# A change to a kernel

A Trainium2 kernel in raw Bass. Each change is traced through the code before it is run; then its result is given, and at the end why.

## The inputs

From the reference program:

~~~python
D_MODEL = 1024
BATCH = 1
SEQ = 256
DEPTH = 2
PLE_DIM = 256
MIX_WIDTH = D_MODEL
RET_HEAD_DIM = 128
RET_HEADS = (MIX_WIDTH // 2) // RET_HEAD_DIM
RET_WIDTH = RET_HEADS * RET_HEAD_DIM
MOBA_HEAD_DIM = 128
MOBA_HEADS = (MIX_WIDTH - RET_WIDTH) // MOBA_HEAD_DIM
MOBA_WIDTH = MOBA_HEADS * MOBA_HEAD_DIM
SPLIT_SIZES = [RET_WIDTH] * 4 + [MOBA_WIDTH] * 4
IN_WIDTH = sum(SPLIT_SIZES)
RET_CHUNK = 128
MOBA_BLOCK = 256
MOBA_TOPK = 3
MOBA_Q_CHUNK = 64
N_BUCKETS = 32
MAX_DISTANCE = 2048
ROPE_THETA = 10000.0
EPS = 1e-6
NEG_INF = -1e30
N_EVEN = (DEPTH + 1) // 2
N_ODD = DEPTH // 2
N_VRES = max(N_EVEN - 1, 0)
MIX_HALF = D_MODEL // 2
RW_WIDTH = MIX_HALF
RW_HEAD_DIM = 64
RW_HEADS = RW_WIDTH // RW_HEAD_DIM
RW_DECAY_RANK = 64
RW_ICLR_RANK = 64
RW_GATE_RANK = 128
RW_VRES_RANK = 32
RW_SHIFT_COLS = 3 * RW_WIDTH + RW_DECAY_RANK + RW_ICLR_RANK + RW_GATE_RANK
RW_LN_EPS = 64e-5
POOL_WIDTH = MIX_HALF
POOL_WINDOWS = (2, 4, 8, 16)
POOL_GROUPS = len(POOL_WINDOWS)
def setup_inputs(seed=0):
    out = dict(first_inputs(seed))
    for name, value in second_inputs(seed + 1).items():
        if name != "x":
            out[name + "_2"] = value
    return out
def setup_inputs(seed=0):
    import zlib
    import numpy as np
    out = dict(_drawn_inputs(seed))
    spreads = {}
    factors = {'ret_norm_g': 3.928,
     'q_norm_g': 8.0,
     'k_norm_g': 8.0,
     'ple_norm_g': 3.144,
     'norm_mix_g_2': 4.44,
     'norm_ffn_g_2': 4.589,
     'rw_w2_2': 5.876,
     'rw_a0_2': 5.714,
     'rw_k_k_2': 53.288,
     'rw_k_a_2': 4.792,
     'rw_ln_g_2': 59.417,
     'rw_ln_b_2': 8.0,
     'pool_scale_2': 7.602,
     'da_q_norm_2': 44.338,
     'da_k_norm_2': 21.554,
     'da_lam_q1_2': 3.786,
     'da_lam_k1_2': 4.448,
     'da_lam_q2_2': 4.761,
     'da_lam_k2_2': 3.936,
     'da_subln_2': 64.0,
     's5_a_re_2': 64.0,
     's5_a_im_2': 64.0,
     's5_log_step_2': 64.0,
     's5_b_re_2': 64.0,
     's5_b_im_2': 64.0,
     's5_c_re_2': 64.0,
     's5_c_im_2': 64.0,
     'moe_b_group_2': 8.0,
     'moe_b_expert_2': 8.0}
    for name, (base, spread) in spreads.items():
        noise = np.random.default_rng([zlib.crc32(name.encode()), seed]).standard_normal(out[name].shape)
        drawn = base * np.exp(spread * noise) if base else spread * noise
        out[name] = jnp.asarray(drawn.astype(out[name].dtype))
    for name, factor in factors.items():
        out[name] = (out[name] * factor).astype(out[name].dtype)
    return out
~~~

## The kernel

This version passes the check below. Parts that the changes do not touch are left out, as marked.

~~~python
from contextlib import ExitStack
import numpy as np
import concourse.bass as bass
from concourse import mybir
P = 128
S = 256
TT = S // P
D = 1024
KT = D // P
HALF = 512
HT = HALF // P
DEPTH = 2
PLE = 256
RH = 4
# ... lines 15 to 38 left out
EXTRA_AT = SPLIT_AT + 2048
# ... lines 40 to 52 left out
def shape_constants():
# ... lines 54 to 65 left out
    half = 64
    inv = (10000.0 ** (-np.arange(half, dtype=np.float32) / half)).astype(np.float32)
    ang = t.astype(np.float32)[None, :] * np.tile(inv, 2)[:, None]
    first["cos"] = np.cos(ang)
    first["sin"] = np.sin(ang) * np.where(p < half, 1.0, -1.0)[:, None]
    lg = np.log1p(-np.power(2.0, -5.0 - np.arange(RH)))
    dec = np.zeros((P, RH, 3 * P))
    for h in range(RH):
# ... lines 74 to 87 left out
    for g, win in enumerate((2, 4, 8, 16)):
# ... lines 89 to 111 left out
    where, at = {}, 0
# ... lines 113 to 116 left out
def ring_chunks():
    out = []
    for l in range(DEPTH):
        out += [("w_in", l, c * 512, c * 512 + 512, KT) for c in IN_ORDER]
        out += [("w_out", l, c * 512, c * 512 + 512, KT) for c in range(2)]
        out += [("w_ple", l, 0, D, 2)]
        out += [("w_ple_gate", l, c * 512, c * 512 + 512, KT) for c in range(2)]
    out += [("even_w_in", 0, c0, c1, KT) for c0, c1 in ((1536, 1792), (512, 1024), (0, 512), (1024, 1536), (1792, 2304))]
    out += [("even_w_out", 0, c * 512, c * 512 + 512, KT) for c in range(2)]
    out += [("odd_w_in", 0, c * 512, c * 512 + 512, KT) for c in (3, 0, 1, 2)]
    out += [("s5_w_glu", 0, 0, HALF, HT)]
    out += [("odd_w_out", 0, c * 512, c * 512 + 512, KT) for c in range(2)]
# ... lines 129 to 131 left out
        self.sem, self.n = nc.alloc_semaphore(name), 0
# ... lines 133 to 140 left out
class Program:
    def __init__(self, nc, A, out, wheres, ctx):
# ... lines 143 to 148 left out
        self.hT = sb("hT", [P, KT, S])
        self.mix = sb("mix", [P, SW])
        self.mixn = self.mix[:, 0:TT * D].rearrange("p (a d) -> p a d", a=TT)
        self.mixT = self.mix[:, TT * D:].rearrange("p (k t) -> p k t", k=KT)
# ... lines 153 to 158 left out
        self.banks = ctx.enter_context(nc.psum_tensor("banks", [P, 8 * 512], F32))
        self.ps = [self.banks[:, b * 512:(b + 1) * 512] for b in range(8)]
# ... lines 161 to 176 left out
        self.extra = [[self.arena[:, EXTRA_AT:EXTRA_AT + SW]], [self.arena[:, EXTRA_AT + SW:EXTRA_AT + 2 * SW]],
                      [self.mix[:, :]],
                      [self.hT[:, :, :].rearrange("p k t -> p (k t)"), self.arena[:, SPLIT_AT:SPLIT_AT + 2048]]]
# ... lines 180 to 182 left out
    def sem(self, name):
        self.phase_sems.append(self.nc.alloc_semaphore(name))
        return self.phase_sems[-1]
# ... lines 186 to 190 left out
        at, n = self.where_res[k]
        return self.res[:, at:at + n]
    def take(self, n):
        at = self.at
# ... lines 195 to 209 left out
        at = self.slot(i)
# ... lines 211 to 216 left out
def stage_norm(g, name, gain, s_gain=None):
# ... lines 218 to 229 left out
    def dve(eng):
# ... lines 231 to 238 left out
        for b in range(4):
            eng.wait_ge(s_tr, b + 1)
            dst = g.hT[:, 2 * b:2 * b + 2, :]
# ... lines 242 to 262 left out
        ins = pe.matmul(bank, lhsT[:, k, tt * P:(tt + 1) * P], w[:, k, n], start=(k == 0), stop=(k == k_all - 1))
# ... lines 264 to 266 left out
        self.sem, self.base = sem, base
    def __call__(self, n):
        return self.sem, self.base + n
class TileNorm:
    def __init__(self, g, sems, bases, at, gain, banks):
        self.g, self.gain, self.banks = g, gain, banks
# ... lines 273 to 279 left out
    def sems(g, name):
        return [g.sem(f"{name}_{k}") for k in ("squares", "eps", "root", "xs", "transposed", "hT")]
    def squares(self, act, tt, ch, place=None):
        half = slice(ch * HALF, (ch + 1) * HALF)
        j = 2 * tt + (ch if place is None else place)
        act.activation(self.g.xs[:, tt, half], self.g.x[:, tt, half], ACT.Square,
# ... lines 286 to 313 left out
    def evacuate(self, dve, tt):
        for b in range(2):
            dve.wait_ge(*self.s_tr(2 * tt + b + 1))
            dst = self.g.hT[:, 4 * b:4 * b + 4, tt * P:(tt + 1) * P]
# ... lines 318 to 325 left out
class FirstSems:
    PER_LAYER = (("prj", "projected", 22), ("ev", "evacuated", 4), ("pc", "p1_copied", 2), ("c11", "c11_out", 2),
                 ("cd", "combined", 12), ("sl", "combined_used", 6), ("ts", "weight_sums", 6), ("t3", "third_weight_sums", 3), ("t4", "fourth_weight_sums", 3),
                 ("as_", "input_sums", 8), ("u", "x_sums", 10), ("rot", "rotated", 4), ("mean", "qk_mean", 2),
                 ("root", "qk_root", 2), ("qkn", "qk_normed", 2), ("qkt", "qk_transposed", 4), ("qkT", "qkT", 4),
                 ("s", "ret_scores", 4), ("sT", "ret_decayed", 4), ("o", "ret_out", 4), ("oe", "ret_out_copied", 2),
                 ("var", "ret_var", 1), ("std", "ret_std", 1), ("ms", "moba_scores", 4), ("mb", "moba_biased", 4),
# ... lines 333 to 337 left out
    def layers(g):
        at = [FirstSems() for _ in range(DEPTH)]
        sems = {k: g.sem("first_" + name) for k, name, _ in FirstSems.PER_LAYER}
        for l, q in enumerate(at):
            (q.prj, q.ev, q.pc, q.c11, q.cd, q.sl, q.ts, q.t3, q.t4, q.as_, q.u, q.rot, q.mean, q.root, q.qkn, q.qkt, q.qkT, q.s, q.sT, q.o, q.oe, q.var, q.std, q.ms, q.mb,
# ... lines 343 to 345 left out
def first_layers(g):
    nc, A, ps = g.nc, g.A, g.ps
# ... lines 348 to 351 left out
    g.at = 0
    bias = g.take(RH * 3 * P)
    table = g.take(4)
    gcol = [None] + [g.take(KT) for _ in range(DEPTH)]
# ... lines 356 to 365 left out
    sT = [g.take(3 * P) for _ in range(RH)]
    assert g.at <= g.arena_size - n_first
    pb = sT
    pbT = [rqk_flat[:, h * 3 * P:(h + 1) * 3 * P] for h in range(RH)]
# ... lines 370 to 375 left out
    x_first = g.mix[:, 0:KT + KT * S]
    first_g = x_first[:, 0:KT]
    first_x = x_first[:, KT:].rearrange("p (k t) -> p k t", k=KT)
    mqk, mqkT = g.xs, g.mixT
    S1, S2, S3, S4 = (g.xs[:, i // 2, (i % 2) * HALF:(i % 2 + 1) * HALF].rearrange("p (k t) -> p k t", k=HT) for i in range(4))
    T2s = [g.spare[:, i * 2048:(i + 1) * 2048].rearrange("p (k n) -> p k n", n=HALF) for i in range(2)]
    T2 = lambda l, which: T2s[(3 * l + which) % 2]
    A11, A12, A21, A22 = (g.hT[:, 4 * k:4 * k + 4, t * P:(t + 1) * P] for t in range(2) for k in range(2))
    o_all = tmp.rearrange("p (g e) -> p g e", e=P)
    by_tile = lambda ap: ap.rearrange("p (a n) -> p a n", a=TT)
    ss, qs, qr = sm[:, 16:32], sm[:, 32:48], sm[:, 48:64]
    mx, rowsum, rinv = sm[:, 64:72], sm[:, 72:80], sm[:, 80:88]
    mu, var, std, rstd = sm[:, 88:96], sm[:, 96:104], sm[:, 104:112], sm[:, 112:120]
    e = g.mixn
    sig = [tmp[:, 0:512], tmp[:, 512:1024]]
# ... lines 391 to 398 stand in the diff
    s_tok = [g.sem(f"first{l}_ple_in_landed") for l in range(DEPTH)]
    s_wide = [g.sem(f"first{l}_wide_gains_landed") for l in range(DEPTH)]
    s_m, s_t, s_r, s_rc = g.sem("table_masked"), g.sem("tables_spread"), g.sem("bias_rows"), g.sem("bias_rows_copied")
    s_w, s_b = g.sem("bias_rows_written"), g.sem("bias_landed")
    norm_sems = TileNorm.sems(g, "first_norm")
    n_in = [TileNorm(g, norm_sems, TileNorm.after(2 * l), (128, 144, 192)[l], gcol[l], (2, 3)) for l in range(DEPTH + 1)]
    n_ple = [TileNorm(g, norm_sems, TileNorm.after(2 * l + 1), 160 + 16 * l, None, (2, 3)) for l in range(DEPTH)]
    layer = FirstSems.layers(g)
    per = KT + 5
    for l in range(DEPTH):
        q = layer[l]
        for i, when in enumerate((q.prj(3), q.prj(4), q.prj(6), q.prj(8), q.prj(15), q.prj(15), q.prj(22), q.prj(22),
                                  q.y(7), q.y(5), q.e(4), q.g(3), q.g(4))):
            g.free_when[per * l + i] = when
    UNITS = ((4, 0), (5, 0), (4, 1), (5, 1), (0, 0), (0, 1), (1, 0), (1, 1))
    UNIT_BANK = (4, 5, 6, 7, 4, 5, 6, 7)
# ... lines 415 to 421 left out
    at_ps = (ps[4], ps[5], ps[4], ps[5], ps[4], ps[5], ps[4])
    done = lambda q, pair, n: q.prj(8 + 7 * pair + n)
    formed = lambda q, pair, n: q.cd(6 * pair + n)
    values_ready = lambda q: ((q.c11(1), q.sl(1), q.sl(3), q.sl(2)) if q is layer[0] else
                              (q.c11(1), formed(q, 0, C12), formed(q, 0, C21), formed(q, 0, C22)))
    gates_ready = lambda q: ((q.c11(2), q.sl(4), q.sl(6), q.sl(5)) if q is layer[0] else
                             (q.c11(2), q.sl(1), q.sl(3), q.sl(2)))
    GATE_BANK = (5, 0, 4, 1)
    O1, O2, O6, O5, O3, O7, O4 = range(1, 8)
    OUT = 2
    MX11, MX12, MX21, MX22 = (g.mixT[:, 4 * k:4 * k + 4, t * P:(t + 1) * P] for t in range(2) for k in range(2))
    SO1, SO2, SO3, SO4 = (rqk_flat[:, i * 512:(i + 1) * 512].rearrange("p (k t) -> p k t", k=HT) for i in range(4))
    X11, X12, X21, X22 = (g.x[:, tt, ch * HALF:(ch + 1) * HALF] for tt in range(2) for ch in range(2))
    part = lambda j: (slice(None), j // 2, slice((j % 2) * HALF, (j % 2 + 1) * HALF))
    with nc.Block() as block:
# ... lines 437 to 446 stand in the diff
                sp.dma_start(g.x[:, tt, :], A["x"][0, tt * P:(tt + 1) * P, :]).then_inc(s_x[tt], 16)
            sp.dma_start(g.res[:, :], A["c_res"]).then_inc(s_res, 16)
            g.send(sp, 2)
            sp.wait_ge(s_m, 1)
            sp.dma_start(table[0:BUCKETS, :], A["rel_bias"]).then_inc(s_tab, 16)
            sp.dma_start(consts, A["c_first"]).then_inc(s_c, 16)
            for l in range(DEPTH):
                for i, name in enumerate(("q_norm_g", "k_norm_g")):
                    sp.dma_start(qkg[l][:, i:i + 1], A[name][l].rearrange("(d o) -> d o", o=1)).then_inc(s_qkg[l], 16)
            g.send(sp, SLOTS)
            sp.dma_start(gcol[1], A["norm_g"][1]).then_inc(s_gain[1], 16)
            sp.dma_start(gcol[2], A["even_norm_g"]).then_inc(s_gain[2], 16)
            for h in range(4):
                sp.wait_ge(s_rc, 1)
                sp.dma_start(scratch[h].rearrange("(r c) j -> r c j", c=4),
# ... lines 462 to 475 left out
        def _(act):
            def copy_out(q, u):
                ch, half = UNITS[u]
                bank = ps[UNIT_BANK[u]]
                act.wait_ge(*q.prj((FIRST_ORDER if q is layer[0] else tuple(range(4))).index(u) + 1))
                dst = {4: mqk[:, half, 0:HALF], 5: mqk[:, half, HALF:D]}[ch]
                if q is layer[0]:
                    act.wait_ge(*n_in[0].s_xs(half + 1))
                    ins = act.activation(dst, bank, ACT.Copy, scale=n_in[0].rstd[:, half:half + 1])
# ... lines 485 to 490 left out
            def used(q, pair, dst, src, tt, sem):
                func = ACT.Silu if pair else ACT.Copy
                if q is layer[0]:
# ... lines 494 to 502 left out
            def other_out(q, pair, n):
                if pair or q is layer[0]:
# ... lines 505 to 535 left out
            for l in range(DEPTH):
                q, n = layer[l], n_ple[l]
# ... lines 538 to 547 left out
                for b in range(4):
                    act.wait_ge(*q.qkt(b + 1))
                    c = 2 if b < 2 else 1
                    act.activation(mqkT[:, 2 * b:2 * b + 2, :], bank2(ps[b]), ACT.Copy, scale=qkg[l][:, c:c + 1]).then_inc(q.qkT.sem, 1)
# ... lines 552 to 557 left out
                act.wait_ge(*q.o(RH))
                for tt in range(TT):
                    act.copy(tmp[:, tt * HALF:(tt + 1) * HALF], ps[6 + tt]).then_inc(q.oe.sem, 1)
                for h in range(RH):
                    act.wait_ge(*q.mb(h + 1))
                    for tt in range(TT):
                        seg = slice(0, P) if tt == 0 else slice(P, 3 * P)
# ... lines 565 to 568 left out
                for h in range(RH):
# ... lines 570 to 609 left out
        def _(dve):
# ... lines 611 to 622 left out
            def rotated(q, l, b):
# ... lines 624 to 628 left out
                lo, hi = slice(0, 64), slice(64, P)
                dve.wait_ge(*q.prj(5 + b))
# ... lines 631 to 647 left out
                if was is not None:
                    dve.wait_ge(*q.u(was))
                return TT_(dst, dst, ps[bank], op)
            def e_eps(q, tt):
                dve.wait_ge(*q.ec(4 * tt + 2))
                dve.tensor_scalar(eeps[:, tt:tt + 1], epart[:, 2 * tt:2 * tt + 1], 1.0 / D, EPS, ALU.mult, ALU.add).then_inc(q.ee.sem, 1)
            def e_normed(q, l, tt):
                dve.wait_ge(*q.er(tt + 1))
                link(dve, dve.reciprocal(erstd[:, tt:tt + 1], eroot[:, tt:tt + 1]))
                dve.scalar_tensor_tensor(out=e[:, tt, :], in0=e[:, tt, :], scalar=erstd[:, tt:tt + 1], in1=pgain[l],
                                         op0=ALU.mult, op1=ALU.mult).then_inc(q.en.sem, 1)
            def gated(q, j):
                dve.wait_ge(*q.en(j // 2 + 1))
                dve.wait_ge(*q.gs(j + 1))
                link(dve, TT_(e[part(j)], e[part(j)], sig[j % 2], ALU.mult))
# ... lines 663 to 671 stand in the diff
                n_in[0].inverse(dve, tt)
                dve.wait_ge(*n_in[0].s_xs(tt + 1))
                dve.wait_ge(s_res, 16)
                dve.tensor_scalar(spread[tt], ident, n_in[0].rstd[:, tt:tt + 1], None, ALU.mult).then_inc(s_dg, 1)
            for l in range(DEPTH):
                q, n = layer[l], n_ple[l]
                after = n_in[l + 1]
                if l:
                    n_in[l].evacuate(dve, 1)
                if l == 0:
                    dve.wait_ge(s_c, 16)
                    dve.wait_ge(s_R, 1)
                    for i, name in enumerate(("cos", "sin")):
                        TT_(scaled[i], con[name], ps[3][:, 0:S], ALU.mult).then_inc(s_tb, 1)
                    dve.wait_ge(s_tb, 2)
# ... lines 687 to 696 left out
                for h in range(RH):
                    dve.wait_ge(*q.s(h + 1))
                    TT_(sT[h], ps[h][:, 0:3 * P], con["decay"][:, h * 3 * P:(h + 1) * 3 * P], ALU.mult).then_inc(q.sT.sem, 1)
# ... lines 700 to 703 left out
                for h in range(RH):
                    dve.wait_ge(*q.ms(h + 1))
# ... lines 706 to 710 left out
                dve.wait_ge(*q.mb(RH))
# ... lines 712 to 725 left out
                dve.wait_ge(*q.p(2 * RH))
                link(dve, dve.reciprocal(rinv, rowsum))
                combine(q, 1, C12)
                for tt in range(TT):
# ... lines 730 to 734 left out
                    dve.wait_ge(*q.mo(RH))
                    dve.wait_ge(*gates_ready(q)[2 * tt + 1])
                    for h in range(RH):
# ... lines 738 to 740 left out
                        if h + 1 < RH:
# ... lines 742 to 789 left out
        def _(pool):
# ... lines 791 to 793 left out
            def sum1(l, which):
                wx, wy = weights(l, which)
                sub(wy[:, 0:4], wy[:, 0:4], wx[:, 0:4]).then_inc(layer[l].ts.sem, 1)
            def sum2(l, which, *read):
                wx, wy = weights(l, which)
                pool.wait_ge(*layer[l].ts(2 * which + 1))
                for when in read:
                    pool.wait_ge(*when)
                sub(T2(l, which), wy[:, 4:8], wy[:, 0:4]).then_inc(layer[l].ts.sem, 1)
            def sum3(l, which, p1):
                wx, wy = weights(l, which)
                pool.wait_ge(*layer[l].ts(2 * which + 2))
                pool.wait_ge(*p1)
                sub(wx[:, 0:4], T2(l, which), wx[:, 0:4]).then_inc(layer[l].t3.sem, 1)
            def sum4(l, which, p2):
                wx, wy = weights(l, which)
                pool.wait_ge(*layer[l].ts(2 * which + 2))
                pool.wait_ge(*p2)
                sub(wx[:, 4:8], T2(l, which), wx[:, 4:8]).then_inc(layer[l].t4.sem, 1)
# ... lines 813 to 820 left out
            for l in range(DEPTH):
                q = layer[l]
                was = layer[l - 1] if l else None
# ... lines 824 to 840 left out
        def _(pe):
            def project(l, u):
                q = layer[l]
                ch, half = UNITS[u]
                bank = ps[UNIT_BANK[u]]
                w = g.chunk(pe, per * l + UNIT_CHUNK[u])
                if ch < 2:
                    for hh in range(2):
                        h = 2 * half + hh
                        for k in range(KT):
                            ins = pe.matmul(bank[:, hh * S:(hh + 1) * S], w[:, k, h * P:(h + 1) * P], g.hT[:, k, :],
                                            start=(k == 0), stop=(k == KT - 1))
                else:
                    for k in range(KT):
                        ins = pe.matmul(bank, g.hT[:, k, half * P:(half + 1) * P], w[:, k, :],
                                        start=(k == 0), stop=(k == KT - 1))
                ins.then_inc(q.prj.sem, 1)
            def product(l, pair, n):
                q = layer[l]
# ... lines 860 to 881 left out
                ins.then_inc(q.prj.sem, 1)
            def out_product(l, n):
                q = layer[l]
# ... lines 885 to 901 left out
                for k in range(HT):
                    ins = pe.matmul(ps[bank], left[:, k, :], right[:, k, :], start=(k == 0), stop=(k == HT - 1))
                ins.then_inc(q.y.sem, 1)
            def mix_transposes(q, tt):
                pe.wait_ge(*q.mix(tt + 1))
                for b in range(2):
                    for kk in range(4):
                        k = 4 * b + kk
                        ins = pe.transpose(ps[2 + b][:, kk * P:(kk + 1) * P], g.mixn[:, tt, k * P:(k + 1) * P], ident)
                    ins.then_inc(q.mt.sem, 1)
            def natural(l, chunk, lhsT, j, bank, sem):
                tt, ch = divmod(j, 2)
                project_natural(g, pe, per * l + chunk, lhsT, ps[bank], tt, slice(0, 512)).then_inc(sem, 1)
            def e_in(l, j):
                tt, ch = divmod(j, 2)
# ... lines 917 to 928 stand in the diff
            for l in range(DEPTH):
                q, n = layer[l], n_ple[l]
                was = layer[l - 1] if l else None
                if was:
                    n_in[l].ready(pe, 0)
                    pe.wait_ge(*was.gs(3))
                    project(l, 0)
                    n_in[l].transposes(pe, 1)
                    pe.wait_ge(*was.gs(4))
                    project(l, 1)
                    n_in[l].ready(pe, 1)
                    pe.wait_ge(*was.ec(8))
                    project(l, 2)
# ... lines 942 to 948 stand in the diff
                        ins = pe.matmul(ps[3][:, tt * P:(tt + 1) * P], g.con("ones"), spread[tt], start=True, stop=True)
                    ins.then_inc(s_R, 1)
                    project(l, 1)
                    project(l, 3)
                if l == 0:
                    pe.wait_ge(s_c, 16)
                    pe.wait_ge(s_t, 1)
                    pe.matmul(ps[0][:, 0:511], tables[0:64].rearrange("p h m -> p (h m)"), con["buckets"][0:64, :],
                              start=True, stop=True).then_inc(s_r, 1)
                for u in (4, 5):
                    pe.wait_ge(*q.ev(u - 3))
                    project(l, u)
                pe.wait_ge(*q.qkn(TT))
                if l == 0:
                    pe.wait_ge(s_rc, 1)
                for b in range(4):
                    for hh in range(2):
                        for tt in range(TT):
                            j = 2 * b + hh
                            ins = pe.transpose(ps[b][:, hh * S + tt * P:hh * S + tt * P + P], mqk[:, tt, j * P:(j + 1) * P], ident)
                    ins.then_inc(q.qkt.sem, 1)
                for u in (6, 7):
                    pe.wait_ge(*q.ev(u - 3))
                    project(l, u)
                pe.wait_ge(*q.rot(1))
                product(l, 0, P1)
                pe.wait_ge(*q.rot(4))
                for h in range(RH):
                    pe.wait_ge(*q.qkT(h + 1))
                    kq = rqk[:, 4 + h, :]
                    pe.matmul(ps[h][:, 0:S], kq[:, 0:P], rqk[:, h, :], start=True, stop=True)
# ... lines 980 to 997 stand in the diff
                    pe.wait_ge(*q.p(2 * h + 2))
                    for j in range(3):
                        ins = pe.transpose(ps[h][:, j * P:(j + 1) * P], pb[h][:, j * P:(j + 1) * P], ident)
                    ins.then_inc(q.pt.sem, 1)
                product(l, 1, P5)
                product(l, 1, P3)
                pe.wait_ge(*q.oe(TT))
                pe.wait_ge(*values_ready(q)[1])
                pe.wait_ge(*values_ready(q)[3])
                for h in range(RH):
                    pe.wait_ge(*q.pT(h + 1))
                    hs = slice(h * P, (h + 1) * P)
                    pe.matmul(ps[6][:, hs], pbT[h][:, 0:P], mv[:, 0, hs], start=True, stop=True)
                    pe.matmul(ps[7][:, hs], pbT[h][:, P:S], mv[:, 0, hs], start=True, stop=False)
                    pe.matmul(ps[7][:, hs], pbT[h][:, S:3 * P], mv[:, 1, hs], start=False, stop=True).then_inc(q.mo.sem, 1)
# ... lines 1013 to 1028 left out
                natural(l, 11, g.hT, 0, GATE_BANK[0], q.g.sem)
                n.transposes(pe, 1)
                pe.wait_ge(*q.x(2))
                natural(l, 12, g.hT, 1, GATE_BANK[1], q.g.sem)
# ... lines 1033 to 1037 left out
                natural(l, 11, g.hT, 2, GATE_BANK[2], q.g.sem)
                n_in[l + 1].transposes(pe, 0)
                natural(l, 12, g.hT, 3, GATE_BANK[3], q.g.sem)
            pe.wait_ge(*layer[DEPTH - 1].ec(8))
# ... lines 1042 to 1048 left out
def even_layer(g, c0):
    nc, A, ps = g.nc, g.A, g.ps
    g.at = 0
# ... lines 1052 to 1054 left out
    k_k, k_a, r_k, pscale, one_ka = (cols[:, c:c + 4] for c in (30, 34, 38, 42, 46))
# ... lines 1056 to 1067 left out
    g.at = SPLIT_AT
# ... lines 1069 to 1082 left out
    hT_flat = g.hT[:, :, :].rearrange("p k t -> p (k t)")
# ... lines 1084 to 1102 left out
    half = lambda ap, q: ap[:, q].rearrange("p a i t -> p (a i) t")
# ... lines 1104 to 1106 left out
    s_prj, s_ev, s_sh = g.sem("even_projected"), g.sem("even_evacuated"), g.sem("even_shifted")
# ... lines 1108 to 1113 left out
    s_A, s_M = g.sem("rwkv_A"), g.sem("rwkv_A_masked")
# ... lines 1115 to 1123 left out
    for c, n in enumerate((1, 3, 5, 7, 9)):
# ... lines 1125 to 1128 left out
    UNIT_BANK = (4, 5, 6, 7, 4, 5, 6, 6, 7)
# ... lines 1130 to 1133 left out
    with nc.Block() as block:
        @block.sync
        def _(sp):
            for dst, name in ((mu, "rw_mu"), (w0, "rw_w0"), (a0, "rw_a0"), (k_k, "rw_k_k"),
                              (k_a, "rw_k_a"), (r_k, "rw_r_k"), (pscale, "pool_scale"), (ec, "c_even")):
                sp.dma_start(dst, A[name]).then_inc(s_par, 16)
            sp.dma_start(lora[0:64, :], A["rw_w2"][0]).then_inc(s_par, 16)
            sp.dma_start(lora[64:P, :], A["rw_a2"][0]).then_inc(s_par, 16)
            sp.dma_start(g2, A["rw_g2"][0]).then_inc(s_par, 16)
            sp.dma_start(pool_w, A["pool_w"][0].rearrange("g c d -> c g d")).then_inc(s_par, 16)
            sp.dma_start(lng, A["rw_ln_g"][0].partition_broadcast(P)).then_inc(s_par, 16)
            sp.dma_start(lnb, A["rw_ln_b"][0].partition_broadcast(P)).then_inc(s_par, 16)
            g.send(sp, c0 + 7)
            first, second = g.moe_landed[0][0:2]
            ring, extra = moe_ring(g, c0 + 7), g.extra
            def weights(pair, j, dst, sem):
                sp.dma_start(dst, A["moe_weights"][0, pair, j]).then_inc(sem[j], 16)
            weights(1, 0, g.spare, second)
            sp.wait_ge(s_prj, 3)
# ... lines 1153 to 1159 stand in the diff
            sp.wait_ge(s_pd, 2)
            router.part_of(sp, 4, 1, extra[3][1])
            sp.wait_ge(s_GH, 4)
            router.part_of(sp, 5, 0, g.xs_flat)
            sp.wait_ge(s_y, TT)
            weights(1, 1, extra[0][0], second)
            weights(1, 2, extra[1][0], second)
            sp.wait_ge(s_mix, TT)
            sp.dma_start(moe_params(g), A["moe_par"][0]).then_inc(g.moe_par_landed[0], 16)
            router.part_of(sp, 4, 0, extra[3][0])
            sp.wait_ge(s_w, 3)
            weights(0, 4, ring[4], first)
            sp.wait_ge(s_w, 4)
            weights(0, 5, ring[5], first)
            weights(1, 3, extra[2][0], second)
# ... lines 1175 to 1181 left out
        def _(act):
            def copy_out(u):
                bank = ps[UNIT_BANK[u]]
# ... lines 1185 to 1191 left out
                ins.then_inc(s_ev, 1)
# ... lines 1193 to 1235 left out
            for q in range(2):
                act.wait_ge(s_T0, q + 1)
                act.copy(half(T, q), of_bank(2 + q)).then_inc(s_T0c, 1)
# ... lines 1239 to 1249 left out
            for lev in range(1, 6):
                for q in range(2):
                    act.wait_ge(s_Z, 2 * (lev - 1) + q + 1)
                    act.copy(half(Z, q), of_bank(q)).then_inc(s_Zc, 1)
# ... lines 1254 to 1284 left out
        def _(dve):
            link, mark = g.dve_steps.link, g.dve_steps.mark
            TT_ = dve.tensor_tensor
            def shift(u):
                dve.wait_ge(s_ev, u + 1)
# ... lines 1290 to 1303 left out
            mark(dve.tensor_scalar(one_ka, k_a, -1.0, 1.0, ALU.mult, ALU.add))
# ... lines 1305 to 1323 left out
            for n in range(4):
                mark(dve.tensor_scalar(tmp[:, n, :], a[:, n, :], k_a[:, n:n + 1], one_ka[:, n:n + 1], ALU.mult, ALU.add))
# ... lines 1326 to 1341 left out
            for j in range(8):
                q = j % 2
                dve.wait_ge(s_A, j + 1)
# ... lines 1345 to 1352 left out
                if j == 1:
                    dve.wait_ge(s_M, 2)
                    dve.wait_ge(s_gc, 2)
                    for p in range(2):
                        link(dve, TT_(half(TTr, p), half(Aab, p), mask8(con["lev0"]), ALU.mult))
                        TT_(half(TTr, p), half(TTr, p), mask8(con["eye"]), ALU.add).then_inc(s_in, 1)
            def masked(lev):
                for q in range(2):
                    if lev > 1:
                        dve.wait_ge(s_Z, 2 * (lev - 2) + q + 1)
                    TT_(half(off, q), half(Aab, q), mask8(con[f"lev{lev}"]), ALU.mult).then_inc(s_off, 1)
# ... lines 1364 to 1375 left out
            for lev in range(1, 6):
                if lev < 5:
                    masked(lev + 1)
                for q in range(2):
                    dve.wait_ge(s_T0c, q + 1)
                    if lev < 5:
                        dve.wait_ge(s_dT, 4 * (lev - 1) + 2 * q + 1)
                        mark(TT_(half(T, q), half(T, q), of_bank(2 + q), ALU.add))
                        dve.wait_ge(s_dT, 4 * (lev - 1) + 2 * q + 2)
                        TT_(half(TTr, q), half(TTr, q), of_bank(4 + q), ALU.add).then_inc(s_up, 1)
                        g.dve_steps.wait(dve)
                        dve.wait_ge(s_up, 2 * (lev - 1) + q + 1)
                    else:
                        dve.wait_ge(s_dT, 16 + q + 1)
                        TT_(half(T, q), half(T, q), of_bank(2 + q), ALU.add).then_inc(s_up, 1)
# ... lines 1391 to 1457 left out
        def _(pe):
            def project(u):
                bank = ps[UNIT_BANK[u]]
                ch = 0 if u == 0 else (u + 1) // 2
                w = g.chunk(pe, c0 + ch)
                if u < 7:
                    for i in range(2):
                        n = (i if u == 0 else 2 * ((u - 1) % 2) + i) * P
                        for kt in range(KT):
                            ins = pe.matmul(bank[:, i * S:(i + 1) * S], w[:, kt, n:n + P], g.hT[:, kt, :],
                                            start=(kt == 0), stop=(kt == KT - 1))
                else:
                    ins = project_natural(g, pe, c0 + ch, g.hT, bank, u - 7, slice(0, 512))
                ins.then_inc(s_prj, 1)
            for u in range(3):
                project(u)
# ... lines 1474 to 1482 left out
            project(3)
# ... lines 1484 to 1491 left out
            for u in range(4, 7):
                pe.wait_ge(s_ev, u - 3)
                project(u)
            pe.wait_ge(s_b, 1)
            pe.wait_ge(s_ev, 4)
            for tt in range(TT):
                for n in range(4):
                    c = tt * 8 + 2 * n
                    ins = pe.matmul(ps[7][:, c:c + 2], tmp[:, n, tt * P:(tt + 1) * P], of_heads[:, n, :],
                                    start=True, stop=True)
            ins.then_inc(s_bo, 1)
            pe.wait_ge(s_rt, 2)
            pe.wait_ge(s_gc, 2)
            for j, (left, right) in enumerate(((a, kk), (k, kk), (a, r), (k, r))):
# ... lines 1506 to 1515 stand in the diff
                        for q in range(2):
                            for c2 in range(2):
                                p0, tk = slice(64 * q, 64 * q + 64), slice(tt * P + 64 * c2, tt * P + 64 * c2 + 64)
                                b = (tt * 4 + i) * 64
                                ins = pe.matmul(ps[A_BANKS[j] + q][64 * c2:64 * c2 + 64, b:b + 64], left[p0, i, tk],
                                                right[p0, i, tk], start=True, stop=True)
                                if tt == 1 and i == 3 and c2 == 1:
                                    ins.then_inc(s_A, 1)
            pe.wait_ge(s_M, 4)
            pe.wait_ge(s_sh, 7)
            for tt in range(TT):
                for n in range(4):
                    ins = pe.transpose(ps[2 + tt][:, n * P:(n + 1) * P], v[:, n, tt * P:(tt + 1) * P], ident)
                ins.then_inc(s_vt, 1)
            for b in range(4):
                src, tt = (k, a)[b // 2], b % 2
                pe.wait_ge(*((s_M, 5 + b) if b < 2 else (s_ev, 6 + b)))
# ... lines 1533 to 1535 left out
            rows = [slice(64 * c2, 64 * c2 + 64) for c2 in range(2)]
            each = [(tt, i, c2) for tt in range(TT) for i in range(4) for c2 in range(2)]
            at = lambda tt, i: slice((4 * tt + i) * 64, (4 * tt + i) * 64 + 64)
# ... lines 1539 to 1545 left out
            pe.wait_ge(s_ev, 9)
# ... lines 1547 to 1556 left out
            for out, left in ((4, Aak), (6, Ark)):
                for tt in range(TT):
                    for h in range(8):
                        for c2 in range(2):
                            hs = slice(h * 64, (h + 1) * 64)
# ... lines 1562 to 1605 left out
            hs = [slice(h * 64, (h + 1) * 64) for h in range(8)]
# ... lines 1607 to 1613 left out
            for c in range(4):
                t, tt = rows[c % 2], c // 2
                tk = slice(c * CH, (c + 1) * CH)
# ... lines 1617 to 1681 left out
class S5:
    def __init__(self, g, name):
        g.at = 0
# ... lines 1685 to 1687 left out
        self.gcol, self.dcol = g.take(KT), g.take(HT)
# ... lines 1689 to 1691 left out
        g.at = EXTRA_AT
# ... lines 1693 to 1700 left out
        g.at = SPLIT_AT
# ... lines 1702 to 1705 left out
        self.temps = g.hT[:, :, :].rearrange("p k t -> p (k t)")
# ... lines 1707 to 1826 left out
def odd_layer(g, c0):
    nc, A, ps, v = g.nc, g.A, g.ps, g.s5
# ... lines 1829 to 1834 left out
    g.at = ODD_SMALL
# ... lines 1836 to 1848 left out
    qk, qkT = g.xs, None
    qkT = g.arena[:, EXTRA_AT:EXTRA_AT + 2048].rearrange("p (h t) -> p h t", h=2 * HT)
# ... lines 1851 to 1854 left out
    s_prj, s_ev = g.sem("odd_projected"), g.sem("odd_evacuated")
# ... lines 1856 to 1859 left out
    s_qk, s_qt, s_qT = g.sem("qk_rotated"), g.sem("qk_transposed"), g.sem("qkT")
# ... lines 1861 to 1864 left out
    segs = (slice(0, P), slice(P, W3))
# ... lines 1866 to 1869 left out
    UNIT_BANK = (5, 6, 7, 4, 5, 6, 7, 5)
# ... lines 1871 to 1875 left out
    with nc.Block() as block:
        @block.sync
        def _(sp):
# ... lines 1879 to 1900 left out
            for half in range(2):
                router.part_of(sp, 3, half, extra[3][half])
# ... lines 1903 to 1911 left out
        def _(act):
            def copy_out(j):
                bank = ps[UNIT_BANK[j]]
# ... lines 1915 to 1923 left out
                ins.then_inc(s_ev, 1)
# ... lines 1925 to 1940 left out
            for b in range(4):
                act.wait_ge(s_qt, b + 1)
                act.copy(qkT[:, 2 * b:2 * b + 2, :], bank2(ps[b])).then_inc(s_qT, 1)
# ... lines 1944 to 1976 left out
        def _(dve):
# ... lines 1978 to 2005 left out
            for tt in range(TT):
                dve.wait_ge(s_ev, 2 * tt + 4)
# ... lines 2008 to 2102 left out
        def _(pe):
            def project(j):
                bank = ps[UNIT_BANK[j]]
                if j < 2:
                    w = g.chunk(pe, c0)
                    for i in range(2):
                        n = (2 * j + i) * P
                        for k in range(KT):
                            ins = pe.matmul(bank[:, i * S:(i + 1) * S], w[:, k, n:n + P], g.hT[:, k, :],
                                            start=(k == 0), stop=(k == KT - 1))
                else:
                    ch, tt = (3, j - 6) if j >= 6 else (1 + j % 2, (j - 2) // 2)
                    ins = project_natural(g, pe, c0 + ch, g.hT, bank, tt, slice(0, 512))
                ins.then_inc(s_prj, 1)
            for j in range(3):
                project(j)
            for a in range(HT):
                pe.wait_ge(s_ev, a // 2 + 1)
                for r in range(2):
                    for j in range(STEP):
                        for i in range(4):
                            w = slice(32 * i, 32 * i + 32)
# ... lines 2125 to 2128 left out
            project(3)
            project(4)
            pe.wait_ge(s_ev, 2)
            project(5)
            pe.wait_ge(s_x, 2)
            pe.wait_ge(s_bur, 1)
            for a in range(HT):
                if a == 2:
                    pe.wait_ge(s_ev, 3)
                    project(6)
                for d in range(STEP):
                    for i in range(4):
                        w = slice(32 * i, 32 * i + 32)
# ... lines 2142 to 2160 left out
            def scores(h):
                if h >= 2:
                    pe.wait_ge(s_mk, h - 1)
                for m in range(2):
                    r = slice(DH * m, DH * m + DH)
                    bank = ps[2 * (h % 2) + m]
                    pe.matmul(bank[:, 0:P], qkT[r, h, 0:P], qkT[r, HT + h, 0:P], start=True, stop=True)
                    ins = pe.matmul(bank[:, P:W3], qkT[r, h, P:S], qkT[r, HT + h, :], start=True, stop=True)
                ins.then_inc(s_sc, 1)
            w_glu = g.chunk(pe, c0 + 4)
            for q in range(2):
                pe.wait_ge(s_ev, (4, 6)[q])
# ... lines 2173 to 2182 left out
            pe.wait_ge(s_ev, 5)
            project(7)
# ... lines 2185 to 2190 left out
            pe.wait_ge(s_ev, 8)
            pe.wait_ge(s_sg, 2)
            for h in range(HT):
# ... lines 2194 to 2206 left out
                hs = slice(h * P, (h + 1) * P)
# ... lines 2208 to 2234 left out
class Router:
    def __init__(self, g, ly):
        n_ = f"moe{ly}_"
        self.g, self.ly = g, ly
        g.at = MOE_AT
        self.gcol = g.take(KT)
        sil_hid = g.take(2 * HID)
        self.sil, self.hid = sil_hid[:, 0:HID], sil_hid[:, HID:]
        at = g.at
        g.at = MOE_AT + KT
        self.wr = g.take(KT * 36).rearrange("p (k n) -> p k n", n=36)
        self.brow = g.take(36)
        self.wg = g.take(KT * 36).rearrange("p (k n) -> p k n", n=36)
# ... lines 2248 to 2253 left out
        g.at = at
# ... lines 2255 to 2260 left out
        xg = g.take(KT * 2 * CAP)
        self.squared = xg[:, 0:HALF]
        self.xg = xg.rearrange("p (k j) -> p k j", k=KT)
# ... lines 2264 to 2266 left out
        self.xT_flat = g.arena[:, 0:KT * S]
        self.xT = self.xT_flat.rearrange("p (k t) -> p k t", k=KT)
# ... lines 2269 to 2274 left out
        (self.s_sq, self.s_eps, self.s_rt, self.s_xs, self.s_tr, self.s_xT, self.s_wg, self.s_lg, self.s_lo, self.s_gd, self.s_ex,
# ... lines 2276 to 2281 left out
    def squares(self, act, tt, ch):
        half, j = slice(ch * HALF, (ch + 1) * HALF), 2 * tt + ch
        act.wait_ge(self.s_x, j + 1)
        act.activation(self.squared, self.g.x[:, tt, half], ACT.Square,
# ... lines 2286 to 2291 left out
    def copy_x(self, act, tt, ch):
        act.wait_ge(self.s_tr, 2 * tt + ch + 1)
        act.copy(self.xT[:, 4 * ch:4 * ch + 4, tt * P:(tt + 1) * P],
                 self.g.ps[6 + ch].rearrange("p (k t) -> p k t", k=4)).then_inc(self.s_xT, 1)
# ... lines 2296 to 2301 left out
    def scale_weights(self, dve):
        dve.wait_ge(self.par_landed, 16)
        dve.tensor_tensor(self.wg, self.wr, self.gcol.unsqueeze(2).to_broadcast([P, KT, 36]), ALU.mult).then_inc(self.s_wg, 1)
# ... lines 2305 to 2316 left out
        g, ps, sm = self.g, self.g.ps, self.g.small
# ... lines 2318 to 2375 left out
    def x_transposes(self, pe, tt, ch):
        pe.wait_ge(self.s_x, 2 * tt + ch + 1)
        if tt:
            pe.wait_ge(self.s_xT, ch + 1)
# ... lines 2380 to 2383 left out
    def logits(self, pe, tt):
        pe.wait_ge(self.s_wg, 1)
        for ch in range(2):
            pe.wait_ge(self.s_xT, 2 * tt + ch + 1)
            for kk in range(4):
                k = 4 * ch + kk
                ins = pe.matmul(self.g.ps[4 + tt][:, 0:36], self.xT[:, k, tt * P:(tt + 1) * P], self.wg[:, k, :],
                                start=(k == 0), stop=(k == KT - 1))
        ins.then_inc(self.s_lg, 1)
    def ranks(self, pe):
        g, ps, sel = self.g, self.g.ps, self.sel
        pe.wait_ge(self.s_xT, 4)
# ... lines 2396 to 2398 left out
        before, ones = g.con("before"), g.con("ones")
# ... lines 2400 to 2408 left out
def expert_functions(g, ly, c0, router):
    nc, A, ps = g.nc, g.A, g.ps
# ... lines 2411 to 2439 left out
    s_G, s_xg, s_gu = g.sem(n_ + "gathered"), g.sem(n_ + "x_copied"), g.sem(n_ + "gate_up_quarters")
# ... lines 2441 to 2448 left out
    if ly == 0:
        g.s5 = S5(g, n_)
        sems = (router.s_sq, router.s_eps, router.s_rt, router.s_xs, router.s_tr, router.s_xT)
# ... lines 2452 to 2455 left out
    def sync(sp):
        def released(j, n, more):
            sp.wait_ge(*((s_gu, n * 4 + (more * 4 + j - 3)) if j < 4 else ((s_da, s_dn)[j - 4], n + more)))
        def load(where, bank, pair, j):
            n = SW // len(where[j])
            for part, dst in enumerate(where[j]):
# ... lines 2462 to 2504 left out
        else:
            for j in range(4):
                at = (slice(None), j // 2, slice((j % 2) * 512, (j % 2 + 1) * 512))
# ... lines 2508 to 2541 left out
    def vector(dve):
# ... lines 2543 to 2549 left out
        def gathered(n):
            for h in range(2):
                dve.wait_ge(s_G, n * 2 + (h + 1))
                k = slice(4 * h, 4 * h + 4)
                dve.tensor_tensor(xg[:, k, :], (b_x, b_dn)[h][:, 0:256].rearrange("p (k j) -> p k j", k=4),
                                  gcol[:, k].unsqueeze(2).to_broadcast([P, 4, 2 * CAP]), ALU.mult).then_inc(s_xg, 1)
        def gathered_first():
            for quarter in range(4):
                h, odd = divmod(quarter, 2)
                dve.wait_ge(*((s_G, h + 1) if odd else (s_G0, h + 1)))
                k = slice(2 * quarter, 2 * quarter + 2)
                dve.tensor_tensor(xg[:, k, :], (b_x, b_dn)[odd][:, h * 128:h * 128 + 128].rearrange("p (k j) -> p k j", k=2),
                                  gcol[:, k].unsqueeze(2).to_broadcast([P, 2, 2 * CAP]), ALU.mult).then_inc(s_xg if odd else s_xg0, 1)
# ... lines 2563 to 2615 left out
    def tensor(pe):
        def gather(n):
            pe.wait_ge(s_pm, n + 1)
            for k in range(KT):
# ... lines 2620 to 2646 left out
        def down(half, where, bank, rounds):
            arrived(where, bank, 4 + half, rounds)
            for f in range(2):
                for nh in range(2):
                    for e in range(2):
                        q = (2 * nh + e) * CAP
                        ins = pe.matmul(b_dn[q:q + CAP, :], hidT[:, 2 * half + f, e * CAP:(e + 1) * CAP],
                                        down_w(where, 4 + half, e)[:, f, nh * 512:(nh + 1) * 512],
                                        start=(half == 0 and f == 0), stop=(half == 1 and f == 1), tile_position=(0, q))
            return ins
        def of_pair(n, where, bank, rounds, opens=False):
            for quarter in range(4):
                if opens:
                    pe.wait_ge(s_xg if quarter % 2 else s_xg0, quarter // 2 + 1)
                elif quarter % 2 == 0:
                    pe.wait_ge(s_xg, n * 2 + (quarter // 2 + 1))
# ... lines 2663 to 2677 left out
            pe.wait_ge(s_xg, n * 2 + 4)
# ... lines 2679 to 2682 left out
            for tt in range(TT):
                for nh in range(2):
                    r = slice(nh * 2 * CAP, (nh + 1) * 2 * CAP)
                    pe.matmul(ps[2 * tt + nh][:, :], PT[r, tt * P:(tt + 1) * P], y[r, :], start=opens, stop=True,
                              skip_group_check=True).then_inc(s_sum[2 * tt + nh], 1)
        def of_last(pairs, rounds):
            for quarter in range(4):
                if quarter % 2 == 0:
                    pe.wait_ge(s_xg, pairs * 2)
# ... lines 2692 to 2707 left out
            pe.wait_ge(s_xg, pairs * 2 + 2)
# ... lines 2709 to 2713 left out
            for tt in range(TT):
                for nh in range(2):
                    r = slice(nh * 2 * CAP, (nh + 1) * 2 * CAP)
# ... lines 2717 to 2742 left out
def moe_params(g):
    return g.arena[:, MOE_AT:MOE_AT + KT + KT * 36 + 36]
# ... lines 2745 to 2747 left out
def weight_plan(g):
    for i, (name, l, c0, c1, kt) in enumerate(ring_chunks()):
# ... lines 2750 to 2759 left out
def laid_out(inputs):
# ... lines 2761 to 2764 left out
    for i, (name, l, n0, n1, kt) in enumerate(chunks):
        w = (a[name] if name in a else a[name + "_2"])[l][:, n0:n1]
        r["ring_weights"][i, :, 0:kt * (n1 - n0)] = w.reshape(kt, P, n1 - n0).transpose(1, 0, 2).reshape(P, -1)
# ... lines 2768 to 2776 left out
    for half in range(2):
        mw[:, :, 4 + half] = dn[:, :, :, half].transpose(0, 1, 4, 2, 3, 5).reshape(DEPTH, NE // 2, P, SW)
# ... lines 2779 to 2781 left out
    xT = a["x"][0].reshape(S, KT, P).transpose(2, 1, 0).reshape(P, KT * S)
# ... lines 2783 to 2788 left out
    wr = np.concatenate([a["moe_w_group_2"], a["moe_w_expert_2"]], axis=2).reshape(DEPTH, KT, P, 36)
# ... lines 2790 to 2804 left out
    for ri, (kb, kc) in enumerate((("s5_b_re_2", "s5_c_re_2"), ("s5_b_im_2", "s5_c_im_2"))):
# ... lines 2806 to 2837 left out
~~~

## The check

Each version is built for the chip and then run in the instruction-level simulator with its race detector on. The run must end, and the outputs must be finite and agree with the reference within bounds. A version can fail by a data race, a semaphore race, a deadlock, NaN or inf, wrong values, a read of memory that it has not written, or a refusal by the build. The simulator fills memory that was never written with NaN and refuses most reads of bytes that still belong to an earlier tile.

## Change 1, to the kernel above

~~~diff
--- before.py
+++ after.py
@@ -391,8 +391,9 @@
     epart, eeps, eroot, erstd = sm[:, 208:212], sm[:, 212:214], sm[:, 214:216], sm[:, 216:218]
     s_x = [g.sem(f"x_landed_{tt}") for tt in range(TT)]
     s_res, s_c, s_tab = g.sem("resident_landed"), g.sem("first_constants_landed"), g.sem("table_landed")
-    s_xT = [g.sem(f"x_first_landed_{i}") for i in range(4)]
-    s_w0 = [g.sem(f"first_weights_landed_{i}") for i in range(4)]
+    PIECES = ((0, 1), (1, 2), (2, 4), (4, 6), (6, 8))
+    s_xT = [g.sem(f"x_first_landed_{i}") for i in range(len(PIECES))]
+    s_w0 = [g.sem(f"first_weights_landed_{i}") for i in range(len(PIECES))]
     s_xg, s_zero, s_dg, s_R, s_tb = (g.sem("first_" + k) for k in ("x_gained", "zeros", "rstd_spread", "rstd_row", "tables_scaled"))
     s_gain = [None] + [g.sem(f"first{l}_gain_landed") for l in range(1, DEPTH + 1)]
     s_qkg = [g.sem(f"first{l}_qk_gain_landed") for l in range(DEPTH)]
@@ -437,10 +438,10 @@
         @block.sync
         def _(sp):
             w0, k0, n0 = g.chunks[0]
-            for i in range(4):
-                at = slice(0 if i == 0 else KT + 2 * i * S, KT + 2 * (i + 1) * S)
+            for i, (k_a, k_b) in enumerate(PIECES):
+                at = slice(0 if i == 0 else KT + k_a * S, KT + k_b * S)
                 sp.dma_start(x_first[:, at], A["x_first"][:, at]).then_inc(s_xT[i], 16)
-                at = slice(2 * i * n0, 2 * (i + 1) * n0)
+                at = slice(k_a * n0, k_b * n0)
                 sp.dma_start(g.ring[:, 0, at], w0[:, at]).then_inc(s_w0[i], 16)
             g.sent = 1
             for tt in range(TT):
@@ -663,9 +664,9 @@
                 TT_(g.x[part(j)], g.x[part(j)], e[part(j)], ALU.add).then_inc(q.gu.sem, 1)
             dve.memset(tmp2[:, 0:P], 0.0).then_inc(s_zero, 1)
             dve.memset(table[:, :], NEG).then_inc(s_m, 1)
-            for i in range(4):
+            for i, (k_a, k_b) in enumerate(PIECES):
                 dve.wait_ge(s_xT[i], 16)
-                for k in (2 * i, 2 * i + 1):
+                for k in range(k_a, k_b):
                     dve.tensor_scalar(g.hT[:, k, :], first_x[:, k, :], first_g[:, k:k + 1], None, ALU.mult).then_inc(s_xg, 1)
             for tt in range(TT):
                 n_in[0].eps(dve, tt)
@@ -917,12 +918,15 @@
                 project_natural(g, pe, per * l + 10, pT[l], ps[6 + ch], tt, slice(ch * HALF, (ch + 1) * HALF)).then_inc(layer[l].e.sem, 1)
             def project_first():
                 w = g.ring[:, 0, :].rearrange("p (k n) -> p k n", n=HALF)
-                for i in range(4):
+                for i, (k_a, k_b) in enumerate(PIECES):
                     pe.wait_ge(s_w0[i], 16)
-                    for k in (2 * i, 2 * i + 1):
-                        pe.wait_ge(s_xg, k + 1)
-                        ins = pe.matmul(ps[UNIT_BANK[0]], g.hT[:, k, 0:P], w[:, k, :], start=(k == 0), stop=(k == KT - 1))
-                ins.then_inc(layer[0].prj.sem, 1)
+                    for half in range(2):
+                        for k in range(k_a, k_b):
+                            pe.wait_ge(s_xg, k + 1)
+                            ins = pe.matmul(ps[UNIT_BANK[2 * half]], g.hT[:, k, half * P:(half + 1) * P], w[:, k, :],
+                                            start=(k == 0), stop=(k == KT - 1))
+                        if k_b == KT:
+                            ins.then_inc(layer[0].prj.sem, 1)
             pe.wait_ge(s_zero, 1)
             for _ in range(8):
                 pe.matmul(ps[7][:, 0:P], tmp2[:, 0:P], tmp2[:, 0:P], start=True, stop=True)
@@ -942,7 +946,6 @@
                     project(l, 3)
                 else:
                     project_first()
-                    project(l, 2)
                     pe.wait_ge(s_res, 16)
                     pe.wait_ge(s_dg, TT)
                     for tt in range(TT):
@@ -980,18 +983,18 @@
                     pe.matmul(ps[h][:, S:3 * P], kq[:, P:S], rqk[:, h, P:S], start=True, stop=True).then_inc(q.s.sem, 1)
                 for n_ in (P6, P2, P5, P3, P7, P4):
                     product(l, 0, n_)
+                pe.wait_ge(*q.qkT(4))
+                for h in range(RH):
+                    pe.wait_ge(*q.sT(h + 1))
+                    pe.matmul(ps[h][:, 0:P], mqkT[:, h, 0:P], mqkT[:, 4 + h, 0:P], start=True, stop=True)
+                    pe.matmul(ps[h][:, P:3 * P], mqkT[:, h, P:S], mqkT[:, 4 + h, :], start=True, stop=True).then_inc(q.ms.sem, 1)
                 pe.wait_ge(*values_ready(q)[0])
                 pe.wait_ge(*values_ready(q)[2])
                 for h in range(RH):
-                    pe.wait_ge(*q.sT(h + 1))
                     hs = slice(h * P, (h + 1) * P)
                     pe.matmul(ps[6][:, hs], sT[h][:, 0:P], rv[:, 0, hs], start=True, stop=True)
                     pe.matmul(ps[7][:, hs], sT[h][:, P:S], rv[:, 0, hs], start=True, stop=False)
                     pe.matmul(ps[7][:, hs], sT[h][:, S:3 * P], rv[:, 1, hs], start=False, stop=True).then_inc(q.o.sem, 1)
-                pe.wait_ge(*q.qkT(4))
-                for h in range(RH):
-                    pe.matmul(ps[h][:, 0:P], mqkT[:, h, 0:P], mqkT[:, 4 + h, 0:P], start=True, stop=True)
-                    pe.matmul(ps[h][:, P:3 * P], mqkT[:, h, P:S], mqkT[:, 4 + h, :], start=True, stop=True).then_inc(q.ms.sem, 1)
                 for n_ in (P1, P6, P2):
                     product(l, 1, n_)
                 for h in range(RH):
@@ -1153,7 +1156,7 @@
             weights(0, 0, ring[0], first)
             sp.wait_ge(s_prj, 5)
             weights(0, 1, ring[1], first)
-            sp.wait_ge(s_A, 3)
+            sp.wait_ge(s_A, 1)
             weights(0, 2, ring[2], first)
             sp.wait_ge(s_prj, 9)
             weights(0, 3, ring[3], first)
@@ -1506,10 +1509,13 @@
                 pe.wait_ge(s_rdy, (2, 3, 4, 4)[j])
                 if j == 2:
                     pe.wait_ge(s_ev, 7)
-                if j == 3:
+                if j == 1:
+                    pe.wait_ge(s_ev, 7)
                     project(7)
+                if j == 2:
                     pe.wait_ge(s_boc, 1)
                     project(8)
+                if j == 3:
                     pe.wait_ge(s_M, 2)
                 for tt in range(TT):
                     for i in range(4):
~~~

### Trace

1. Hunks in order.
   - (a) `PIECES` replaces four equal pieces, and `s_xT` and `s_w0` grow to five semaphores each.
   - (b) The sync queue loads `x_first` (in `g.mix`) and ring slot 0 by those pieces.
   - (c) DVE forms `g.hT[:, k, :]` by pieces and increments `s_xg`.
   - (d) `project_first` now computes two halves, in banks `UNIT_BANK[0]` and `UNIT_BANK[2]`.
   - (e) `project(l, 2)` goes for layer 0.
   - (f) The MoBA score matmuls into `ps[0..3]` move ahead of the retention output matmuls into `ps[6]` and `ps[7]`. The `q.sT(h + 1)` wait goes with them.
   - (g) The sync wait `s_A` 3 becomes 1 before ring[2].
   - (h) Even-layer units 7 and 8 are projected at j=1 and j=2.

2. (a, b) Do the pieces cover everything? For x, i=0 gives columns 0 to 8+256, i=1 gives 264 to 520, i=2 gives 520 to 1032, and i=4 ends at 8+2048. There is no gap and no overlap. The gains `first_g`, columns 0:8, ride in piece 0. The ring slices are `k_a*n0` to `k_b*n0`, that is 0, 1, 2, 4, 6, 8 times n0, also complete. Each DMA has its own semaphore and 16 increments, so no wait can be met by another transfer. Two more semaphores are allocated; the total cannot be formed from the printed lines. Any other reader of `s_xT[3]` would be in left-out lines.

3. (c) DVE waits `s_xT[i]` at 16, then writes k=0; k=1; k=2,3; 4,5; 6,7. That is eight `s_xg` increments in k order, as before. The new names `k_a` and `k_b` are local to each function here; the even layer's `k_a` is in another function.

4. (d) PE run by hand.
   - Piece 0: wait `s_w0[0]`; half 0, k=0, wait `s_xg` 1, matmul into bank 4 with start. Half 1, k=0, into bank 6 with start.
   - Piece 2: half 0 does k=2,3 in bank 4, then half 1 does k=2,3 in bank 6.
   - Piece 4: half 0 does k=6,7 with stop and increments `prj` to 1; half 1 does the same and increments to 2.

   Could the second start clear the first group's bits? The Trainium skill's PSUM page puts the zero region at one bank, and 4 and 6 are different banks. The groups stay whole.

5. (d, e) Does the numbering still fit? `copy_out` waits `FIRST_ORDER.index(u) + 1` on layer 0. The old issue order was 0, 2, 1, 3, and the new one is the same: unit 0 gives 1, unit 2 gives 2, then `project(l, 1)` and `project(l, 3)`. Unit 2 is `(4, 1)`, chunk column 4, token half 1, which is exactly `g.hT[:, k, P:2P]` against slot 0. Slot 0 is freed at `q.prj(3)`, after both halves. The removed `g.chunk` call concerned slot 0, whose five landings are awaited through `s_w0`. The body of `g.chunk` is left out.

6. (g) What does `s_A` 1 promise? On PE, `project(4)` to `project(6)` are issued before the j loop, and matmuls complete in program order, so `s_A` 1 implies `s_prj` 7. Units 5 and 6 use chunk c0+3. The neighbouring waits fit ring[1] on chunk 2 (`s_prj` 5), ring[2] on chunk 3 and ring[3] on chunk 4 (`s_prj` 9). Chunk 3 is no longer read at `s_A` 1, so the earlier load has its reader behind it.

7. (h) Bank 6 for unit 7 needs unit 6 evacuated, and `pe.wait_ge(s_ev, 7)` now stands in j=1 before `project(7)`. Bank 7 for unit 8 held unit 3 (waited by `s_ev` 4) and the bonus sums, whose copy is `s_boc`, waited at j=2. The old j=2 wait on `s_ev` 7 is covered by the j=1 wait in queue order. `s_M` 2 still precedes the j=3 matmuls. Could `s_boc` depend on `s_A` 5? The producer is left out; nothing printed makes such a cycle. `A_BANKS` is left out too, but the old j=3 projections into 6 and 7 preceded the `s_M` wait, which argues against j=2 occupying them.

8. (f) Do the score matmuls have a free bank? For h=0, `q.sT(1)` says DVE has read `ps[0][:, 0:3P]`; for h=3, `q.sT(4)` does so for `ps[3]`. The products use banks 4 and 5. `mqkT` is guarded by `q.qkT(4)`. The output matmuls that follow read `sT[h]` after all four `sT` waits have passed on PE, so their read after write is ordered.

9. (f) What did `q.ms` also promise before? Formerly all `q.o` matmuls preceded `ms` on PE, so `ms(1)` implied that every read of `sT[0..3]` was over. Now `ms(1)` fires while the matmuls reading `sT` have not even been issued: PE still waits `values_ready(q)[0]` and `[2]`. Who writes those bytes after `ms`? The allocation says `pb = sT`, the same memory. DVE runs `for h in range(RH): dve.wait_ge(*q.ms(h + 1))` and produces `q.mb`, the biased scores.

10. Is that DVE result stored in `pb[h]`? The store line is left out. ACT is protected in either case: it does `act.wait_ge(*q.o(RH))` before its `q.mb` loop. DVE has no printed wait on `q.o` between the `sT` loop and the `ms` loop; four lines there are hidden. The retention step just above writes its result from `ps[h]` to SBUF in `sT[h]`, and a biased score stored the same way lands in `pb[h]`, that is in `sT[h]`. Then for h=0 DVE writes `sT[0]` after `ms(1)`, while PE later reads `sT[0][:, 0:P]` as `lhsT` for `ps[6]`, and no printed wait orders the two. If the sum stays in PSUM, only ACT writes `pb`, and its wait on `o(RH)` orders it.

11. Does any other order close it? `ms` is the only PE progress that the printed DVE lines await there, and `values_ready` waits face the other way. The self wait `dve.wait_ge(*q.mb(RH))` comes later and adds nothing. No cycle appears: on the printed lines DVE's `ms` work only becomes possible sooner.

12. Weighing. The piece split, the bank pairing, the ring wait and the even-layer moves hold on the printed lines. The one guarantee removed without a printed replacement is that `ms` follows the last read of `sT`, while `pb` shares its bytes. The likely first failure is a data race between the DVE bias store and the PE retention output matmuls. The hidden store target keeps a pass well possible.

Verdict before the run: it fails with a data race (chance of passing: 46 in 100).

### Result

The version passed the check. It also gave the right result on a Trainium2 chip.

## Why change 1 passed

A near version failed with a data race:

~~~text
PsumBankConflict: PSUM bank conflict (core 0): PE WRITE(banks) and the earlier Activation READ(banks) both use PSUM bank 6, partitions 0-31, and nothing orders them: the earlier instruction is Activation instruction #159 and engine PE is only synchronized with Activation instructions through #157.
Prior Instruction I-2746 : ACT TensorCopy wait:S[even_shifted]>=5 out=[dt.float32@mix_set+2049:[[4096, 128], [257, 2], [1, 256]]] in=[dt.float32@banks_set+3072:[[4096, 128], [1, 512]]]  update:S[even_evacuated]++1
[cut]
~~~

From that version to this one:

~~~diff
--- before.py
+++ after.py
@@ -1511,4 +1511,5 @@
                     pe.wait_ge(s_ev, 7)
                 if j == 1:
+                    pe.wait_ge(s_ev, 7)
                     project(7)
                 if j == 2:
~~~

The easiest break is PSUM bank 6 in the even layer. `UNIT_BANK = (4, 5, 6, 7, 4, 5, 6, 6, 7)` gives units 6 and 7 the same bank, and `project(7)` now comes at j == 1, ahead of the old `s_ev` 7 wait at j == 2. The `pe.wait_ge(s_ev, 7)` under `if j == 1:` makes PE wait until ACT's seventh copy-out has read the bank.

The near version lacks only that line. Before `project(7)` the printed PE code then waits on `s_ev` only up to 4. Its message reports a PE write and the earlier Activation read on "PSUM bank 6", with PE synchronized only through #157 while the reader is #159. That reader updates `even_evacuated` and reads offset 3072, which is 6 × 512, so bank 6. It is likely unit 6's copy-out, with `project(7)` the writer; the message prints no PE instruction.

The deciding rule is in the message and the Trainium skill's PSUM page: accesses by two engines to one bank and quadrant must be ordered. The page adds that the chip does not arbitrate. No chip result is shown for the version without the wait.

For the moved MoBA scores, `q.sT(h + 1)` orders the reuse of `ps[h]`, and `act.wait_ge(*q.o(RH))` holds ACT's later work behind the retention products.

The trace in hindsight. Step 10 went wrong. It quoted `pb = sT` rightly, then took DVE's biased score, stored there, to be unordered with PE's reads; in lines left out, DVE's `ms` loop also does `dve.wait_ge(*q.o(h + 1))` before it writes `pb[h]`. No printed line makes that store. An alias is a race only with an unordered writer; ACT, which writes after `q.mb`, first executes `act.wait_ge(*q.o(RH))`, and PE then transposes `pb[h]` after `q.p(2 * h + 2)`. Step 10 itself noted that lines there are hidden, and step 12 still ranked the store as the likely failure. The clean run under the race detector shows no unordered write into `sT`.

Step 7 closed bank 6 correctly with the line that the near version lacks. It asked whether the moved `s_boc` wait could need a later `s_A`, but not the same of `s_ev` 7, which PE now awaits after two `s_A` increments instead of four. The run ended, so no such cycle exists. The other counts, including `s_prj` 7 at `s_A` 1, hold.

To carry over. When a projection is moved earlier on PE, look up its bank's previous user and check that the wait for that user's evacuation moved with it. When buffers share bytes, look for a wait that orders the writer, also in lines left out, before calling the overlap a race.
